# A change to a kernel

A Trainium2 kernel in Tile for eight cores. Each change is traced through the code before it is run; then its result is given, and at the end why.

## The inputs

From the reference program:

~~~python
D_MODEL = 1024
BATCH = 1
SEQ = 512
DEPTH = 2
HEAD_DIM = 64
GRID_W = 64
NA_HEADS = 4
NA_WIN_ROWS = 8
NA_WIN_COLS = 16
DIL_HEADS = 6
DIL_PATTERNS = ((128, 1), (512, 4), (2048, 16))
DIL_Q_BLOCK = 128
CONV_CH = 384
CONV_WIDTH = 31
ROPE_THETA = 10000.0
NORM_EPS = 1e-6
NEG_INF = -1e30
NA_W = NA_HEADS * HEAD_DIM
DIL_W = DIL_HEADS * HEAD_DIM
D_MIX = NA_W + DIL_W + CONV_CH
D_IN = 4 * NA_W + 4 * DIL_W + 3 * CONV_CH
kernel_name = "hybrid_na_dilated_conformer_block"
_drawn_inputs = setup_float32
def setup_float32(seed: int = 0) -> dict:
    key = jax.random.key(0)
    ks = jax.random.split(key, 13)
    f32 = jnp.float32
    x = jax.random.normal(ks[0], (BATCH, SEQ, D_MODEL), f32)
    norm_g = 1.0 + 0.01 * jax.random.normal(ks[1], (DEPTH, D_MODEL), f32)
    w_in = jax.random.normal(ks[2], (DEPTH, D_MODEL, D_IN), f32) * D_MODEL ** -0.5
    na_rpb = 0.02 * jax.random.normal(ks[3], (DEPTH, NA_HEADS, 2 * NA_WIN_ROWS - 1, 2 * NA_WIN_COLS - 1), f32)
    conv_w = jax.random.normal(ks[4], (DEPTH, CONV_WIDTH, CONV_CH), f32) * CONV_WIDTH ** -0.5
    conv_b = 0.01 * jax.random.normal(ks[5], (DEPTH, CONV_CH), f32)
    conv_ln_g = 1.0 + 0.01 * jax.random.normal(ks[6], (DEPTH, CONV_CH), f32)
    conv_ln_b = 0.01 * jax.random.normal(ks[7], (DEPTH, CONV_CH), f32)
    pw_w = jax.random.normal(ks[8], (DEPTH, CONV_CH, CONV_CH), f32) * CONV_CH ** -0.5
    pw_b = 0.01 * jax.random.normal(ks[9], (DEPTH, CONV_CH), f32)
    w_out = jax.random.normal(ks[10], (DEPTH, D_MIX, D_MODEL), f32) * D_MIX ** -0.5
    final_g = 1.0 + 0.01 * jax.random.normal(ks[11], (D_MODEL,), f32)
    return {"x": x, "norm_g": norm_g, "w_in": w_in, "na_rpb": na_rpb, "conv_w": conv_w,
            "conv_b": conv_b, "conv_ln_g": conv_ln_g, "conv_ln_b": conv_ln_b, "pw_w": pw_w,
            "pw_b": pw_b, "w_out": w_out, "final_g": final_g}
def setup_float32(seed=0):
    import zlib
    import numpy as np
    out = dict(_drawn_inputs(seed))
    spreads = {}
    factors = {'norm_g': 8.0,
     'na_rpb': 8.0,
     'conv_b': 8.0,
     'conv_ln_g': 8.0,
     'conv_ln_b': 8.0,
     'pw_b': 8.0,
     'final_g': 5.652}
    for name, (base, spread) in spreads.items():
        noise = np.random.default_rng([zlib.crc32(name.encode()), seed]).standard_normal(out[name].shape)
        drawn = base * np.exp(spread * noise) if base else spread * noise
        out[name] = __import__('jax').numpy.asarray(drawn.astype(out[name].dtype))
    for name, factor in factors.items():
        out[name] = (out[name] * factor).astype(out[name].dtype)
    return out
def setup_inputs():
    return {k: jnp.asarray(v).astype(jnp.bfloat16) for k, v in setup_float32(0).items()}
~~~

## The kernel

This version passes the check below. Parts that the changes do not touch are left out, as marked.

~~~python
import numpy as np
import ml_dtypes
import concourse.bass as bass
from concourse import mybir
from concourse.replica_groups import get_cc_xor_peer_info
BF = mybir.dt.bfloat16
F32 = mybir.dt.float32
F32R = mybir.dt.float32r
HF = mybir.dt.float16
AF = mybir.ActivationFunctionType
ALU = mybir.AluOpType
AX = mybir.AxisListType
G8 = [list(range(8))]
NEG = -1e30
EPS = 1e-6
UNIT = float(np.log(2.0) / 53)
D, S, HD = 1024, 512, 64
TOK = 64
ORDER = ("""
ABa QKa ho QKb entC ABb t1 t2 CG thb u2b u2a fp0 thg fp1 cgb cga GK Bt1 Bt0 mix ks2 bsh SH qf ks1
conv kf:A qst thf thsh gs gsh S3 cv1:A S1 cv2:A A3 qsm S0 qsf sendC S2 A0 Ss E3 Z0 A1 E0 Z1 waitC R3
entY Z2 E1 A2 T3 R0 mu C3:A R1 T0 csq T1 E2 C0:V Z3 cgm C1:A ss R2 resA vt:A As T2 V0 ms C2:V Es pow
V1 V3 dg V2 Rs rb yf Ts pwb W2 yn Cs:A sendY yg Vs tny W1 ysh act sendS pw waitY resB yc out1 waitS
yk4 out2 out3a out3b
""".split(), """
QKa ho QKb GK entC t2 t1 CG ks1 ks2 mix thg thf SH kf:V ABa thsh cga qf qst cgb ABb gs gsh S2 thb S3
A2 S0 Z0 u2a E2 qsm u2b Z1 A3 qsf conv A0 E3 R2 E0 R3 Ss R0 cv1:A S1 cv2:A Z2 A1 sendC Z3 As E1 T2
T3 vt:V waitC Es T0 entY R1 mu C0:V T1 csq resA C2:A Rs ss C3:V C1:A Ts V0 ms Cs:V V2 pow V3 cgm V1
dg Vs yf rb W1 yn sendY ysh yg W2 sendS tny waitY act resB pwb waitS pw yk4 out1 yc out2 out3a out3b
""".split())
TB = (0, 1, 2)
BANK = (
    dict(zab=0, zqk=1, zcg=2, fp0=3, fp1=4, zgk=5, qmp=6, zsh=1, cps=0, S3=2, S1=4, qsm=3, S0=6,
         S2=5, Ss=1, zv=0, P3=3, mu=2, P0=6, P1=4, ss=5, xo=3, P2=6, rb=2, Ps=4, pwp=0, w2=1, w1=5),
    dict(zqk=0, zgk=1, zcg=2, qmp=3, zsh=4, zab=5, S2=6, S3=0, S0=3, zv=2, qsm=1, cps=4, Ss=6,
         S1=5, P2=1, P3=0, P0=3, mu=4, P1=5, xo=6, ss=2, Ps=3, rb=1, w1=5, w2=0, pwp=2),
)
def input_shard_spec():
    every = ("core_a", "core_b", "hbm")
    return {
        "x": (None, every, None),
        "conv_w": (None, None, every),
    }
def _tables():
    bf = ml_dtypes.bfloat16
    ident = np.eye(128, dtype=np.float32)
    mix = np.zeros((128, 128), np.float32)
    for d in range(64):
        sw = (d + 32) % 64
        mix[d, d] = 1
        mix[64 + sw, d] = 1
        mix[sw, 64 + d] = 1
        mix[64 + d, 64 + d] = 1
    pair = np.zeros((128, 128), np.float32)
    for p in range(128):
        pair[p, p] = 1
        pair[p, (p + 64) % 128] = 1
    idb = np.zeros((128, 48), np.float32)
    for c in range(48):
# ... lines 60 to 84 left out
    na = np.tile(np.where(win, 0.0, 7.6e31), (2, 16)).astype(bf)
# ... lines 86 to 91 left out
def kernel(tc, ins, outs):
# ... lines 93 to 100 left out
    rpbs = nc.dram_tensor("rpbs", [2, 640], BF)
    out = outs[0][0]
    V, A, P_, T = nc.vector, nc.scalar, nc.gpsimd, nc.tensor
# ... lines 104 to 106 left out
    with sbp as sb, wkp as wk, psp as ps, tc.manual_schedule():
        def psum(b, name="pz"):
            return ps.tile([128, S], F32, name=name, tag=f"b{b}", bufs=1)
        x_own = sb.tile([64, D], BF, name="x_own")
        nc.sync.dma_start(x_own[:], ins["x"][0])
        cst = sb.tile([128, 688], BF, name="cst")
        nc.sync.dma_start(cst[:], consts_d[:])
        ident, mix, pair, idb = cst[:, 0:128], cst[:, 128:256], cst[:, 256:384], cst[:, 384:432]
        flip = cst[:, 432:560]
        rts = sb.tile([64, 2, S], F32, name="rts")
        gT = sb.tile([128, 2, 8], BF, name="gT")
        act0 = sb.tile([1, 2], F32, name="act0")
        V.memset(act0[:], 0.0)
        A.activation(act0[:, 0:1], act0[:, 1:2], AF.Square)
        with nc.allow_non_contiguous_dma(reason="small vectors"):
            A.dma_start(gT[:], ins["norm_g"].rearrange("l (p m) -> p l m", p=128))
        sel = sb.tile([128, 4], F32, name="sel")
        wd = [sb.tile([31, 48], BF, name=f"wd{l}") for l in range(2)]
        A.dma_start(wd[0][:], ins["conv_w"][0])
        A.dma_start(rts[:], rot_d[:])
        W = []
        for l in range(2):
            W.append(dict(
                qk=sb.tile([128, 8, 128], BF, name=f"wqk{l}"),
                gk=sb.tile([128, 8, 128], BF, name=f"wgk{l}"),
                v=sb.tile([128, 8, 128], BF, name=f"wv{l}"),
                sh=sb.tile([128, 8, 128], BF, name=f"wsh{l}"),
                ab=sb.tile([128, 8, 112], BF, name=f"wab{l}"),
                cg=sb.tile([128, 8, 64], BF, name=f"wcg{l}"),
                wo=sb.tile([128, 8, D], BF, name=f"wo{l}"),
                pw=sb.tile([128, 3, 384], BF, name=f"wpw{l}"),
            ))
            P_.memset(W[l]["ab"][:, :, 48:64], 0.0)
            P_.memset(W[l]["cg"][:, :, 48:64], 0.0)
        hi = pid // 4
        blk = pid % 4
        def fullcol(jj):
            return bass.ds(pid * 64 + hi * (768 + 128 * jj) + 256 * jj, 64)
        def shcol(jj):
            return bass.ds(hi * 64 + (1024 + 256 + 384 * jj), 64)
        def load(l, *names, eng=nc.sync):
            wi = ins["w_in"][l].rearrange("(p m) c -> p m c", p=128)
            w = W[l]
            wo = ins["w_out"][l]
            for n in names:
                cols = dict(qk=(fullcol(0), fullcol(1)), gk=(fullcol(3), shcol(1)), v=(fullcol(2), shcol(2)),
                            sh=(shcol(0), shcol(3))).get(n)
                if cols:
                    eng.dma_start(w[n][:, :, 0:64], wi[:, :, cols[0]])
                    eng.dma_start(w[n][:, :, 64:128], wi[:, :, cols[1]])
                elif n == "ab":
                    nc.sync.dma_start(w["ab"][:, :, 0:48], wi[:, :, bass.ds(pid * 48 + 2560, 48)])
                    nc.sync.dma_start(w["ab"][:, :, 64:112], wi[:, :, bass.ds(pid * 48 + 2944, 48)])
                elif n == "cg":
                    nc.sync.dma_start(w["cg"][:, :, 0:48], wi[:, :, bass.ds(pid * 48 + 3328, 48)])
                elif n == "pw":
                    nc.sync.dma_start(w["pw"][:], ins["pw_w"][l].rearrange("(p j) n -> p j n", p=128))
                elif n == "wo0":
                    nc.sync.dma_start(w["wo"][:, 4, :], wo[512:640, :])
                elif n == "wo1":
                    nc.sync.dma_start(w["wo"][:, 5:8, :], wo[640:1024, :].rearrange("(p j) d -> p j d", p=128))
                elif n == "wo2":
                    nc.sync.dma_start(w["wo"][:, 0:4, :], wo[0:512, :].rearrange("(p k) d -> p k d", p=128))
                elif n == "rg":
                    src = rpbs[l:l + 1, :]
                    ap = bass.AP(tensor=src.tensor, offset=src.offset + 80 - 79, ap=[[1, 64], [31, 17], [1, 64]])
                    nc.sync.dma_start(rg[l][:], ap)
                elif n == "prm":
                    with nc.allow_non_contiguous_dma(reason="small vectors"):
                        for i, nm in enumerate(("conv_ln_g", "conv_ln_b")):
                            nc.sync.dma_start(prm_b[:, :, i, :], ins[nm].rearrange("l (p j) -> p l j", p=128))
                    nc.sync.dma_start(pbr[:], ins["pw_b"][:, :].unsqueeze(0))
                elif n == "cb":
                    with nc.allow_non_contiguous_dma(reason="small vectors"):
                        for r0 in (0, 64):
                            nc.sync.dma_start(cbb[r0:r0 + 48, :],
                                              ins["conv_b"][:, bass.ds(pid * 48, 48)].rearrange("l c -> c l"))
                elif n == "cm":
                    nc.sync.dma_start(cm[:], cm_d[bass.ds(pid * 128, 128)])
                elif n == "bst":
                    nc.sync.dma_start(bst[:], bst_d[bass.ds(pid * 128, 128)])
                elif n == "fg":
                    for hh in range(2):
                        nc.sync.dma_start(fgb[64 * hh:64 * hh + 64, :],
                                          ins["final_g"][512 * hh:512 * hh + 512].unsqueeze(0).to_broadcast([64, 512]))
                elif n == "sel":
                    nc.sync.dma_start(sel[:], sel_d[bass.ds(pid * 128, 128)])
                elif n == "wd1":
                    nc.sync.dma_start(wd[1][:], ins["conv_w"][1])
                else:
                    raise KeyError(n)
        zpad = sb.tile([2, 2, 80], BF, name="zpad")
        prm_b = sb.tile([128, 2, 2, 3], BF, name="prm_b")
        prm = sb.tile([128, 2, 2, 3], F32, name="prm")
        pbr = sb.tile([1, 2, 384], BF, name="pbr")
        cbb = sb.tile([112, 2], BF, name="cbb")
        cbv = sb.tile([112, 2], F32, name="cbv")
        rt = sb.tile([128, 2, S], F32, name="rt")
        rtq = sb.tile([64, 2, 128], F32, name="rtq")
        cm = sb.tile([128, 1024], BF, name="cm")
        bst = sb.tile([128, S], BF, name="bst")
        bsh = sb.tile([128, S], F32, name="bsh")
        rg = [sb.tile([64, 17, 64], BF, name=f"rg{l}") for l in range(2)]
        Bt = [sb.tile([128, 1024], F32, name=f"Bt{l}") for l in range(2)]
        fgb = sb.tile([128, S], BF, name="fgb")
        fall = [sb.tile([128, 8, 256], BF, name=f"fall{i}") for i in range(2)]
        gate = sb.tile([1, 8], HF, name="gate")
        gate_d = nc.dram_tensor("gate_d", [1, 8], HF)
        ngate = [0]
        def hold(src):
            g = ngate[0]
            ngate[0] += 1
            P_.tensor_copy(gate[:, g:g + 1], src)
            nc.sync.dma_start(gate_d[:, g:g + 1], gate[:, g:g + 1])
        V.memset(zpad[:], 0.0)
        onesh = sb.tile([128, 128], HF, name="onesh")
        V.memset(onesh[:], 1.0)
        onesw = sb.tile([128, S], HF, name="onesw")
        V.memset(onesw[:], 1.0)
        load(0, "sel", "qk", "ab")
        nc.sync.dma_start(bass.AP(tensor=rpbs.tensor if hasattr(rpbs, "tensor") else rpbs, offset=0,
                                  ap=[[640, 2], [545, 2], [1, 80]]), zpad[:])
        mhalf = sb.tile([128, 1], F32, name="mhalf")
        V.memset(mhalf[:], -0.5)
        ones = sb.tile([128, 128], BF, name="ones")
        V.memset(ones[:], 1.0)
        twos = sb.tile([1, 64], BF, name="twos")
        V.memset(twos[:], 2.0)
        cN = sb.tile([128, 128], HF, name="cN")
        V.memset(cN[:], -1.0)
        cA = sb.tile([128, 128], HF, name="cA")
        P_.memset(cbb[:], 0.0)
        onesf = sb.tile([64, 128], F32, name="onesf")
        V.memset(onesf[:], 1.0)
        u2 = [sb.tile([112, 272], HF, name=f"u2{l}") for l in range(2)]
        wqt = [sb.tile([128, 2, 16], BF, name=f"wqt{l}") for l in range(2)]
        Wc = [sb.tile([112, 16, 112], BF, name=f"wc{l}") for l in range(2)]
        for l in range(2):
            V.memset(u2[l][:], 0.0)
            V.memset(wqt[l][:], 0.0)
            V.memset(Wc[l][:, :, 48:64], 0.0)
        def warm_up(n):
            if not n:
                return
            warm = psum(6)
            for i in range(n):
                T.matmul(warm[:], onesh[:], onesw[:], start=True, stop=True)
        warm_up(5)
        gTf = sb.tile([128, 2, 8], F32, name="gTf")
        identf = sb.tile([64, 64], F32, name="identf")
        xs = wk.tile([64, 4], F32, name="xs")
        xsq = wk.tile([64, D], BF, name="xsq")
        A.activation(xsq[:, 0:512], x_own[:, 0:512], AF.Square, accum_out=xs[:, 0:1])
        V.tensor_tensor_reduce(xsq[:, 512:1024], x_own[:, 512:1024], x_own[:, 512:1024], 1.0, 0.0,
                               ALU.mult, ALU.add, xs[:, 1:2])
        V.tensor_scalar(xs[:, 2:3], xs[:, 0:1], xs[:, 1:2], EPS * D, ALU.add, ALU.add)
        P_.tensor_tensor(xs[:, 3:4], xs[:, 2:3], mhalf[0:64, :], ALU.pow)
        V.tensor_scalar(identf[:], ident[0:64, 0:64], float(D) ** 0.5, None, ALU.mult)
        V.tensor_copy(gTf[:], gT[:])
        xn = psum("o")[:].rearrange("p (m t) -> p m t", m=8)
        for m in range(8):
            T.matmul(xn[:, m, :], x_own[:, m::8], ident[0:64, 0:64], start=True, stop=True)
        warm_up(3)
        xg0 = wk.tile([128, 8, 64], F32, name="xg")
        V.tensor_tensor(xg0[:], xn, gTf[:, 0, :].unsqueeze(2).to_broadcast([128, 8, 64]), ALU.mult)
        pairf = sb.tile([128, 128], F32, name="pairf")
        P_.tensor_copy(pairf[:], pair)
        identh = sb.tile([128, 128], HF, name="identh")
        A.copy(identh[:], ident)
        mixr = sb.tile([128, 128], F32R, name="mixr")
        A.copy(mixr[:], mix)
        swapr = sb.tile([128, 128], F32R, name="swapr")
        A.copy(swapr[:], cst[:, 560:688])
        identr = sb.tile([128, 128], F32R, name="identr")
        halves = [slice(0, 4), slice(4, 8)]
        def new_h(l):
            return sb.tile([128, 8, 8, 64], HF, name=f"h{l}")
        def gather_h(cc, h, mine):
            for i, ms_ in enumerate(halves):
                cc.remote_dma_broadcast_einops(h[:, ms_], mine[:, ms_], remote_sem=cc.sems[i],
                                               repeat="R p m t -> S p m R t")
            hold(mine[0:1, 4, 0:1])
            for i, ms_ in enumerate(halves):
                cc.wait_inc(cc.sems[i], 16, acquire=[h[:, ms_]])
        flips = sb.tile([64, 64], BF, name="flips")
        def wc_mm(l):
            wtp = psum(5)
            T.matmul(wtp[0:48, 0:31], wd[l][:], ident[0:31, 0:31], start=True, stop=True)
            return wtp
        def build_wc(l, wtp):
            wtp = wtp[0:48]
            q = wqt[l]
            V.tensor_scalar(q[0:48, 0, :], wtp[:, 0:31:2], 0.5, None, ALU.mult)
            V.tensor_scalar(q[64:112, 0, 0:15], wtp[:, 1:31:2], 0.5, None, ALU.mult)
            V.tensor_scalar(q[0:48, 1, 1:16], wtp[:, 1:31:2], 0.5, None, ALU.mult)
            V.tensor_scalar(q[64:112, 1, :], wtp[:, 0:31:2], 0.5, None, ALU.mult)
            for p in range(2):
                V.tensor_tensor(Wc[l][:, :, 64 * p:64 * p + 48],
                                               idb[0:112].unsqueeze(1).to_broadcast([112, 16, 48]),
                                               q[0:112, p, :].unsqueeze(2).to_broadcast([112, 16, 48]), ALU.mult)
        def bias_mm(l, hh, b):
            fp = psum(b, "fp")
            for half in range(2):
                r0 = 8 * hh + 1 - half
                T.matmul(fp[64 * half:64 * half + 64, :], flips[:],
                         rg[l][:, r0:r0 + 8, :].rearrange("p a b -> p (a b)"), start=True, stop=True)
            return fp
        def bias_add(l, hh, fp):
            c5 = slice(512 * hh, 512 * hh + 512)
            V.scalar_tensor_tensor(Bt[l][:, c5], cm[:, c5], UNIT, fp[:], ALU.mult, ALU.add)
        def sum_rows(src, b):
            ss = psum(b, "ss")
            for i, a in enumerate(src):
                T.matmul(ss[0:64, 0:1], a, ones[:, 0:1], start=(i == 0), stop=(i == len(src) - 1))
            return ss
        def rstd(ss, n, ms):
            V.tensor_scalar(ms[:, 0:1], ss[0:64, 0:1], EPS * n, None, ALU.add)
        def rpow(ms):
            P_.tensor_tensor(ms[:, 1:2], ms[:, 0:1], mhalf[0:64, :], ALU.pow)
        def rdiag(ms, k=1.0):
            dg = wk.tile([64, 64], F32, name="dg")
            V.tensor_scalar(dg[:], identf[:], ms[:, 1:2], k, ALU.mult, ALU.mult)
            return dg
        def rbcast(dg, b):
            rb = psum(b, "rb")
            T.matmul(rb[:, 0:64], onesf[:], dg[:], start=True, stop=True)
            return rb
        rb = rbcast(rdiag(xs[:, 2:4]), 6)
        mine0 = wk.tile([128, 8, 64], HF, name="mine0")
        for ms_ in halves:
# ... lines 337 to 354 left out
        for l in range(2):
            w = W[l]
            hf = h[:].rearrange("p m r t -> p m (r t)")
            def zmm(z, wt, ms_):
                for m in ms_:
                    T.matmul(z, wt[:, m, :], hf[:, m, :], start=(m == 0), stop=(m == 7))
            t1 = wk.tile([128, S], F32R, name="t1")
            t2 = wk.tile([128, S], F32R, name="t2")
            qf = wk.tile([64, S], F32R, name="qf")
            kf = wk.tile([64, S], F32R, name="kf")
            ho = wk.tile([128, 8, 128], HF, name="ho")
            thb = wk.tile([112, S], F32, name="thb")
            thg = wk.tile([128, 256], F32, name="thg")
            csrc = wk.tile([48, 8, 128], HF, name="csrc")
            crec = wk.tile([128, 3, 128], HF, name="crec")
            ccn = wk.tile([128, 3, 64], F32, name="ccn")
            csq = wk.tile([128, 3, 64], BF, name="csq")
            yn = wk.tile([128, 3, 64], F32, name="yn")
            tny = wk.tile([128, 3, 64], F32, name="tny")
            act = wk.tile([128, 3, 64], HF, name="act")
            yc = wk.tile([128, 3, 64], HF, name="yc")
            lms = wk.tile([64, 2], F32, name="lms")
            ks = wk.tile([128, S], F32R, name="ks")
            qst = wk.tile([128, 128], F32R, name="qst")
            qsf = wk.tile([128, 128], F32R, name="qsf")
            thf = wk.tile([64, S], F32, name="thf")
            gs = wk.tile([64, S], F32, name="gs")
            thsh = wk.tile([128, 128], F32, name="thsh")
            gsh = wk.tile([64, 128], F32, name="gsh")
            vt = wk.tile([128, 4, 128], HF, name="vt")
            yf = wk.tile([64, 8, 64], HF, name="yf")
            yr = wk.tile([128, 4, 64], HF, name="yr")
            ysh = wk.tile([64, 128], HF, name="ysh")
            yshr = wk.tile([64, 8, 128], HF, name="yshr")
            yk4 = wk.tile([128, 64], HF, name="yk4")
            o = psum("o")
            P = {}
            X = {}
            def bk(n):
                if n not in P:
                    P[n] = psum(BANK[l][n], n)
                return P[n]
            def cp(e, out_, in_):
                if e == "A":
                    A.copy(out_, in_)
                else:
                    V.tensor_copy(out_, in_)
            def gated(out_, th, z):
                V.scalar_tensor_tensor(out_, th, 1.0, z, ALU.add, ALU.mult)
            def lnb(i):
                return prm[:, l, i, :].unsqueeze(2).to_broadcast([128, 3, 64])
            def st_Z(t):
                for m in range(8):
                    T.matmul(bk("zv")[:, 128 * t:128 * t + 128], hf[:, m, 128 * t:128 * t + 128], w["v"][:, m, :],
                             start=(m == 0), stop=(m == 7))
            def st_CG():
                for m in range(8):
                    for hh in range(2):
                        T.matmul(bk("zcg")[64 * hh:64 * hh + 64, 0:256], w["cg"][:, m, :],
                                 hf[:, m, 256 * hh:256 * hh + 256], start=(m == 0), stop=(m == 7))
            def st_cg(hh):
                rows = slice(64 * hh, 64 * hh + 48)
                gated(csrc[:, 4 * hh:4 * hh + 4, 64:128], thg[rows, :].rearrange("p (s t) -> p s t", t=64),
                      bk("zcg")[rows, 0:256].rearrange("p (s t) -> p s t", t=64))
            def st_conv():
                for jj in range(16):
                    T.matmul(bk("cps")[0:112, 0:256], Wc[l][:, jj, :], u2[l][:, jj:jj + 256],
                             start=(jj == 0), stop=(jj == 15))
            def st_cv(e, ph):
                y = bk("cps")[64 * ph:64 * ph + 48, 0:256].rearrange("p (s t) -> p s t", t=32)
                b = cbv[64 * ph:64 * ph + 48, l:l + 1]
                if e == "A":
                    A.activation(csrc[:, :, ph:64:2], y, AF.Identity, bias=b)
                else:
                    V.tensor_scalar(csrc[:, :, ph:64:2], y, b, None, ALU.add)
            def st_SH():
                for m in range(8):
                    T.matmul(bk("zsh")[:, 0:128], w["sh"][:, m, :], ho[:, m, :], start=(m == 0), stop=(m == 7))
            def st_mix():
                T.matmul(bk("qmp")[:], identr[:], t1[:], start=True, stop=False)
                T.matmul(bk("qmp")[:], swapr[:], t2[:], start=False, stop=True)
            def st_qst():
                V.tensor_tensor(qst[0:64, :], bk("zsh")[0:64, 0:128], rtq[:, 0, :], ALU.mult)
                V.tensor_tensor(qst[64:128, :], bk("zsh")[0:64, 0:128], rtq[:, 1, :], ALU.mult)
            def q_of(u):
                return qsf[:] if u == "s" else qf[:, 128 * int(u):128 * int(u) + 128]
            def st_S(u):
                T.matmul(bk("S" + u)[:], q_of(u), ks[:] if u == "s" else kf[:], start=True, stop=True)
            def st_A(u):
                bias = bsh[:] if u == "s" else Bt[l][:, 448 - 128 * int(u):960 - 128 * int(u)]
                X["sc" + u] = wk.tile([128, S], F32, name="sc", bufs=3)
                X["st" + u] = wk.tile([128, 4], F32, name="st", bufs=6)
                V.tensor_tensor_reduce(X["sc" + u][:], bk("S" + u)[:], bias, 1.0, 3e38, ALU.add, ALU.min,
                                       X["st" + u][:, 1:2])
            def st_E(u):
                st = X["st" + u]
                X["pr" + u] = wk.tile([128, S], HF, name="pr", bufs=5)
                A.activation(X["pr" + u][:], X["sc" + u][:], AF.Exp, bias=st[:, 1:2], scale=-1.0, accum_out=st[:, 2:3])
            def st_R(u):
                st = X["st" + u]
                V.reciprocal(st[:, 3:4], st[:, 2:3])
                X["dg" + u] = wk.tile([128, 128], HF, name="dgn", bufs=5)
                V.tensor_scalar(X["dg" + u][:], identh[:], st[:, 3:4], 0.5, ALU.mult, ALU.mult)
            def st_T(u):
                for t in range(4):
                    T.matmul(bk("P" + u)[:, 128 * t:128 * t + 128], X["pr" + u][:, 128 * t:128 * t + 128],
                             X["dg" + u][:], start=True, stop=True)
            def st_C(e, u):
                X["pT" + u] = wk.tile([128, S], HF, name="pT", bufs=5)
                cp(e, X["pT" + u][:], bk("P" + u)[:])
            def st_V(u):
                v0 = 64 if u == "s" else 0
                oT = o[64:128, 0:128] if u == "s" else o[0:64, 128 * int(u):128 * int(u) + 128]
                for t in range(4):
                    T.matmul(oT, vt[:, t, v0:v0 + 64], X["pT" + u][:, 128 * t:128 * t + 128],
                             start=(t == 0), stop=(t == 3))
            def enter(outs_, n):
                X["cc"] = cc = tc.collective(replica_groups=G8, shared_outs=outs_, sems=n)
                X["c"] = cc.__enter__()
            def leave():
                X["cc"].__exit__(None, None, None)
            def st_sendC():
                cc = X["c"]
                cc.remote_dma_broadcast_einops(
                    crec[:], csrc[:],
                    remote_sem=cc.sems[0], rearrange="R (i j) S f -> S (R i) j f", sizes={"i": 16, "j": 3})
                hold(csrc[0:1, 0, 0:1])
                load(l, "wo1", "wo2")
                if l == 0:
                    P_.tensor_copy(prm[:], prm_b[:])
            def st_waitC():
                X["c"].wait_inc(X["c"].sems[0], 16, acquire=[crec[:]])
                leave()
            def st_sendY():
                cc = X["c"]
                cc.remote_dma_broadcast_einops(
                    yr[:], yf[:],
                    remote_sem=cc.sems[0], rearrange="R (i k) S t -> S (R i) k t", sizes={"i": 16, "k": 4})
            def st_sendS():
                cc = X["c"]
                cc.remote_dma_broadcast_einops(yshr[:], ysh[:], remote_sem=cc.sems[1], repeat="R p t -> S p R t")
                if l == 0:
                    hold(ysh[0:1, 0:1])
                    load(1, "rg", "qk", "ab", "gk", "cg")
            def st_waitY():
                X["c"].wait_inc(X["c"].sems[0], 16, acquire=[yr[:]])
            def st_waitS():
                X["c"].wait_inc(X["c"].sems[1], 16, acquire=[yshr[:]])
                leave()
            def st_yk4():
                yfl = yshr[:].rearrange("p r t -> p (r t)")
                P_.tensor_copy(yk4[0:64, :], yfl[:, bass.ds(pid * 64, 64)])
                P_.tensor_copy(yk4[64:128, :], yfl[:, bass.ds(pid * 64 + 512, 64)])
                if l == 0:
                    X["h"] = new_h(1)
                    enter([X["h"][:]], 2)
                else:
                    enter([f[:] for f in fall], 4)
            def st_ho():
                P_.tensor_copy(ho[:], hf[:, :, bass.ds(blk * 128, 128)])
                if l == 0:
                    P_.tensor_copy(cbv[:], cbb[:])
                else:
                    for f in fall:
                        P_.memset(f[:], 0.0)
            def j3(z):
                return z[:, 0:192].rearrange("p (j t) -> p j t", j=3)
            def st_mu():
                for jo in range(3):
                    for jj in range(3):
                        T.matmul(bk("mu")[:, 64 * jo:64 * jo + 64], (cA if jj == jo else cN)[:], crec[:, jj, 0:64],
                                 start=(jj == 0), stop=(jj == 2))
            def st_pwb():
                for jo in range(3):
                    T.matmul(bk("pwp")[:, 64 * jo:64 * jo + 64], pbr[0:1, l, jo::3], twos[:], start=jo == 0, stop=False,
                             skip_group_check=True)
            def st_pw():
                for jo in range(3):
                    for jj in range(3):
                        T.matmul(bk("pwp")[:, 64 * jo:64 * jo + 64], w["pw"][:, jj, jo::3], act[:, jj, :],
                                 start=False, stop=(jj == 2), skip_group_check=True)
            def st_res(b):
                z = bk("xo") if b == 0 else P.setdefault("xoB", psum("o", "xoB"))
                if l == 0:
                    for m in range(4):
                        T.matmul(z[:, 64 * m:64 * m + 64], x_own[:, 4 * b + m::8], ident[0:64, 0:64], start=m == 0,
                                 stop=False, skip_group_check=True)
                else:
                    for hh in range(2):
                        rows = slice(64 * hh, 64 * hh + 64)
                        first = True
                        for xx in (xhi, xlo):
                            for m in range(8):
                                T.matmul(z[rows, m:256:8], xx[:, m, :],
                                         ident[:, 64 * hh + 32 * b:64 * hh + 32 * b + 32], start=first, stop=False,
                                         skip_group_check=True)
                                first = False
            def st_bsh():
                P_.tensor_copy(rtq[:], rts[:, :, bass.ds(blk * 128, 128)])
                P_.tensor_scalar(bsh[:], bst[:], UNIT, None, ALU.mult)
            def yt(k):
                return yr[:, k, :] if k < 4 else yk4[:] if k == 4 else yc[:, k - 5, :]
            def st_out(ks_, bs=range(2)):
                for b in bs:
                    z = P["xoB" if b else "xo"]
                    if l == 0:
                        for m in range(4):
                            for k in ks_:
                                T.matmul(z[:, 64 * m:64 * m + 64], w["wo"][:, k, 4 * b + m::8], yt(k), start=False,
                                         stop=k == 7, skip_group_check=True)
                    else:
                        for k in ks_:
                            for hh in range(2):
                                c0 = 512 * hh + 256 * b
                                T.matmul(z[64 * hh:64 * hh + 64, 0:256], yt(k), w["wo"][:, k, c0:c0 + 256],
                                         start=False, stop=(k == 7), skip_group_check=True)
            steps = dict(
                QKa=lambda: zmm(bk("zqk")[:], w["qk"], range(4)), QKb=lambda: zmm(bk("zqk")[:], w["qk"], range(4, 8)),
                ABa=lambda: zmm(bk("zab")[0:112], w["ab"], range(4)),
                ABb=lambda: zmm(bk("zab")[0:112], w["ab"], range(4, 8)),
                GK=lambda: zmm(bk("zgk")[:], w["gk"], range(8)), CG=st_CG, SH=st_SH, mix=st_mix, conv=st_conv,
                t1=lambda: V.tensor_tensor(t1[:], bk("zqk")[:], rt[:, 0, :], ALU.mult),
                t2=lambda: V.tensor_tensor(t2[:], bk("zqk")[:], rt[:, 1, :], ALU.mult),
                ho=st_ho,
                qf=lambda: A.activation(qf[:], bk("qmp")[0:64, :], AF.Copy, scale=-0.125),
                kf=lambda e: cp(e, kf[:], bk("qmp")[64:128, :]),
                thb=lambda: A.activation(thb[64:112, :], bk("zab")[64:112, :], AF.Tanh, scale=0.5),
                u2a=lambda: gated(u2[l][0:48, 8:264], thb[64:112, 1::2], bk("zab")[0:48, 1::2]),
                u2b=lambda: gated(u2[l][64:112, 7:263], thb[64:112, 0::2], bk("zab")[0:48, 0::2]),
                thg=lambda: A.activation(thg[:], bk("zcg")[:, 0:256], AF.Tanh, scale=0.5),
                cga=lambda: st_cg(0), cgb=lambda: st_cg(1),
                cv1=lambda e: st_cv(e, 0), cv2=lambda e: st_cv(e, 1),
                qst=st_qst,
                qsm=lambda: T.matmul(bk("qsm")[:, 0:128], mixr[:], qst[:], start=True, stop=True),
                qsf=lambda: A.activation(qsf[:], bk("qsm")[:, 0:128], AF.Copy, scale=-0.125),
                thsh=lambda: A.activation(thsh[64:128, :], bk("zsh")[64:128, 0:128], AF.Tanh, scale=0.5),
                gsh=lambda: gated(gsh[:], thsh[64:128, :], bk("zsh")[64:128, 0:128]),
                ks1=lambda: V.tensor_tensor(ks[0:64, :], bk("zgk")[64:128, :], rts[:, 0, :], ALU.mult),
                ks2=lambda: V.tensor_tensor(ks[64:128, :], bk("zgk")[64:128, :], rts[:, 1, :], ALU.mult),
                thf=lambda: A.activation(thf[:], bk("zgk")[0:64, :], AF.Tanh, scale=0.5),
                gs=lambda: gated(gs[:], thf[:], bk("zgk")[0:64, :]),
                vt=lambda e: cp(e, vt[:].rearrange("p t c -> p (t c)"), bk("zv")[:]),
                sendC=st_sendC, entC=lambda: enter([crec[:]], 1), entY=lambda: enter([yr[:], yshr[:]], 2), waitC=st_waitC, sendY=st_sendY, sendS=st_sendS, waitY=st_waitY, waitS=st_waitS,
                yk4=st_yk4, resA=lambda: st_res(0), resB=lambda: st_res(1), bsh=st_bsh,
                mu=st_mu,
                csq=lambda: A.activation(csq[:], j3(bk("mu")), AF.Square, scale=1.0 / 384),
# ... lines 601 to 604 left out
                cgm=lambda: V.tensor_tensor(ccn[:], j3(bk("mu")), lnb(0), ALU.mult),
                yn=lambda: V.tensor_tensor(yn[:], ccn[:], P["rb"][:, 0:64].unsqueeze(1).to_broadcast([128, 3, 64]),
                                           ALU.mult),
                yg=lambda: V.tensor_tensor(yn[:], yn[:], lnb(1), ALU.add),
                tny=lambda: A.activation(tny[:], yn[:], AF.Tanh, scale=0.5),
                act=lambda: gated(act[:], tny[:], yn[:]), pw=st_pw, pwb=st_pwb,
                yc=lambda: V.scalar_tensor_tensor(yc[:], j3(bk("pwp")), 0.25, crec[:, :, 64:128], ALU.mult, ALU.mult),
                yf=lambda: V.tensor_tensor(yf[:].rearrange("p s t -> p (s t)"), o[0:64, :], gs[:], ALU.mult),
                ysh=lambda: V.tensor_tensor(ysh[:], o[64:128, 0:128], gsh[:], ALU.mult),
                out1=lambda: st_out(range(4)), out2=lambda: st_out((4,)),                 out3a=lambda: st_out((5, 6, 7), (0,)), out3b=lambda: st_out((5, 6, 7), (1,)),
            )
            def st_W(n, i):
                z = bk(n)
                for _ in range(i):
                    T.matmul(z[:], onesh[:], onesw[:], start=True, stop=True)
            steps.update(W1=lambda: st_W("w1", 3), W2=lambda: st_W("w2", 3))
            for hh in range(2):
                steps[f"fp{hh}"] = lambda hh=hh: P.update({f"fp{hh}": bias_mm(l, hh, BANK[l][f"fp{hh}"])})
                steps[f"Bt{hh}"] = lambda hh=hh: bias_add(l, hh, P[f"fp{hh}"])
            for t in range(4):
                steps[f"Z{t}"] = lambda t=t: st_Z(t)
# ... lines 626 to 629 left out
            for name in ORDER[l]:
                n, _, e = name.partition(":")
                if e:
                    steps[n](e)
                else:
                    steps[n]()
            if l == 0:
                x1 = [P[n][:, 0:256].rearrange("p (m t) -> p m t", m=4) for n in ("xo", "xoB")]
                sq = wk.tile([128, 8, 64], BF, name="sq")
                xg = wk.tile([128, 8, 64], F32, name="xg")
                for ms_, x in zip(halves, x1):
                    A.activation(sq[:, ms_], x, AF.Square)
                    V.tensor_tensor(xg[:, ms_], x, gTf[:, 1, ms_].unsqueeze(2).to_broadcast([128, 4, 64]), ALU.mult)
                xms = wk.tile([64, 2], F32, name="xms")
                ss = sum_rows([sq[:, m, :] for m in range(8)], TB[2])
                rstd(ss, D, xms)
                rpow(xms)
                for hh in range(2):
                    P[f"fp{hh}"] = bias_mm(1, hh, TB[hh])
                bias_add(1, 0, P["fp0"])
                rb = rbcast(rdiag(xms), TB[2])
                mine1 = wk.tile([128, 8, 64], HF, name="mine1")
                for ms_ in halves:
                    V.tensor_tensor(mine1[:, ms_], xg[:, ms_], rb[:, 0:64].unsqueeze(1).to_broadcast([128, 4, 64]), ALU.mult)
                h = X["h"]
                gather_h(X["c"], h, mine1)
                leave()
                xhi = sb.tile([128, 8, 64], BF, name="xhi")
                for ms_, x in zip(halves, x1):
                    A.copy(xhi[:, ms_], x)
                xlo = sb.tile([128, 8, 64], BF, name="xlo")
                for ms_, x in zip(halves, x1):
                    V.tensor_tensor(xlo[:, ms_], x, xhi[:, ms_], ALU.subtract)
                bias_add(1, 1, P["fp1"])
                load(1, "sh", "v", "pw", "wo0", "fg")
                wtp = wc_mm(1)
                build_wc(1, wtp)
                warm_up(7)
            else:
                fh = [slice(0, 256), slice(256, 512)]
                xb = [P[n][:, 0:256] for n in ("xo", "xoB")]
                fsq = wk.tile([128, S], BF, name="fsq")
                fst = wk.tile([128, 6], F32, name="fst")
                xf = wk.tile([128, S], F32, name="xf")
                for i in range(2):
                    A.activation(fsq[:, fh[i]], xb[i], AF.Square, accum_out=fst[:, i:i + 1])
                V.tensor_tensor(xf[:, fh[0]], xb[0], fgb[:, fh[0]], ALU.mult)
                fss = psum(TB[2], "fss")
                for i in range(2):
                    T.matmul(fss[:, 0:1], pairf[:], fst[:, i:i + 1], start=(i == 0), stop=(i == 1))
                V.tensor_scalar(fst[:, 2:3], fss[:, 0:1], 1.0 / D, EPS, ALU.mult, ALU.add)
                P_.tensor_tensor(fst[:, 3:4], fst[:, 2:3], mhalf[:, 0:1], ALU.pow)
                V.tensor_tensor(xf[:, fh[1]], xb[1], fgb[:, fh[1]], ALU.mult)
                fo = [wk.tile([128, 256], BF, name=f"fo{i}") for i in range(2)]
                V.tensor_scalar(fo[0][:], xf[:, fh[0]], fst[:, 3:4], None, ALU.mult)
                A.activation(fo[1][:], xf[:, fh[1]], AF.Copy, scale=fst[:, 3:4])
                pieces = [(i, hh) for i in range(2) for hh in range(2)]
                cc = X["c"]
                for arm in tc.SwitchCoreId([mybir.EngineType.Pool], n=128):
                    r = arm.logical % 8
                    to = get_cc_xor_peer_info(arm.logical, r)
                    for k, (i, hh) in enumerate(pieces):
                        rows = slice(64 * hh, 64 * hh + 64)
                        cc.remote_dma(fall[i][rows, r, :], fo[i][rows], remote_sem=cc.sems[k], pid=to.peer_pid,
                                      routing_id=to.peer_routing_id, dma_engine_mask=to.peer_dma_mask)
                    if r == 0:
                        n = sum(get_cc_xor_peer_info(arm.logical + k, k).peer_dma_mask.bit_count()
                                for k in range(8))
                        for k, (i, hh) in enumerate(pieces):
                            cc.wait_inc(cc.sems[k], n, acquire=[fall[i][64 * hh:64 * hh + 64]])
                leave()
                for i, hh in pieces:
                    eng = nc.sync if hh else nc.scalar
                    c0 = 512 * hh + 256 * i
                    eng.dma_start(out[:, c0:c0 + 256].rearrange("(r t) f -> t r f", r=8),
                                  fall[i][64 * hh:64 * hh + 64])
~~~

## The check

Each version is built for the chip and then run in the instruction-level simulator with its race detector on. The run must end, and the outputs must be finite and agree with the reference within bounds. A version can fail by a data race, a semaphore race, a deadlock, NaN or inf, wrong values, a read of memory that it has not written, or a refusal by the build. The simulator fills memory that was never written with NaN and refuses most reads of bytes that still belong to an earlier tile. Tile gives a tile its slot at its first write; tiles of one tag take their slots in the order in which the code first writes them, while other ready work may be reordered; a deadlock over slots is found when the kernel is built.

## Change 1, to the kernel above

~~~diff
--- before.py
+++ after.py
@@ -17,21 +17,21 @@
 D, S, HD = 1024, 512, 64
 TOK = 64
 ORDER = ("""
-ABa QKa ho QKb entC ABb t1 t2 CG thb u2b u2a fp0 thg fp1 cgb cga GK Bt1 Bt0 mix ks2 bsh SH qf ks1
-conv kf:A qst thf thsh gs gsh S3 cv1:A S1 cv2:A A3 qsm S0 qsf sendC S2 A0 Ss E3 Z0 A1 E0 Z1 waitC R3
-entY Z2 E1 A2 T3 R0 mu C3:A R1 T0 csq T1 E2 C0:V Z3 cgm C1:A ss R2 resA vt:A As T2 V0 ms C2:V Es pow
-V1 V3 dg V2 Rs rb yf Ts pwb W2 yn Cs:A sendY yg Vs tny W1 ysh act sendS pw waitY resB yc out1 waitS
+ABa QKa ho ABb entC QKb thb u2b CG t1 t2 fp0 thg u2a mix Bt0 fp1 kf:A cga conv cgb qf Bt1 bsh SH
+cv2:A cv1:A S3 thsh S1 A3 S2 GK sendC qst E3 A1 R3 E1 waitC entY A2 T3 ks2 mu C3:A S0 R1 E2 Z0 A0 T1
+thf R2 Z1 E0 ks1 qsm T2 Z2 C1:A R0 qsf Z3 gs C2:A Ss csq gsh T0 vt:A As ss resA C0:A V2 ms cgm Es V1
+pow V0 V3 dg Rs rb yf pwb Ts W1 yn Cs:A sendY yg tny Vs W2 ysh act sendS pw waitY resB out1 yc waitS
 yk4 out2 out3a out3b
 """.split(), """
-QKa ho QKb GK entC t2 t1 CG ks1 ks2 mix thg thf SH kf:V ABa thsh cga qf qst cgb ABb gs gsh S2 thb S3
-A2 S0 Z0 u2a E2 qsm u2b Z1 A3 qsf conv A0 E3 R2 E0 R3 Ss R0 cv1:A S1 cv2:A Z2 A1 sendC Z3 As E1 T2
-T3 vt:V waitC Es T0 entY R1 mu C0:V T1 csq resA C2:A Rs ss C3:V C1:A Ts V0 ms Cs:V V2 pow V3 cgm V1
+QKa ho QKb GK entC t2 t1 CG ks2 ks1 mix thg thf SH kf:V ABa thsh cgb qf qst cga ABb gs gsh S2 thb S3
+A2 S0 Z0 u2a E2 qsm u2b Z1 A3 qsf conv A0 E3 R2 E0 R3 Ss R0 cv2:A S1 cv1:A Z2 A1 sendC Z3 As E1 T2
+T3 vt:V waitC Es T0 entY R1 mu C0:V T1 csq resA C2:A Rs ss V0 C3:V C1:A Ts ms V2 Cs:V pow V3 V1 cgm
 dg Vs yf rb W1 yn sendY ysh yg W2 sendS tny waitY act resB pwb waitS pw yk4 out1 yc out2 out3a out3b
 """.split())
-TB = (0, 1, 2)
+TB = (0, 1, 2, 3)
 BANK = (
-    dict(zab=0, zqk=1, zcg=2, fp0=3, fp1=4, zgk=5, qmp=6, zsh=1, cps=0, S3=2, S1=4, qsm=3, S0=6,
-         S2=5, Ss=1, zv=0, P3=3, mu=2, P0=6, P1=4, ss=5, xo=3, P2=6, rb=2, Ps=4, pwp=0, w2=1, w1=5),
+    dict(zab=0, zqk=1, zcg=2, fp0=3, qmp=4, fp1=5, cps=6, zsh=1, S3=0, S1=3, S2=2, zgk=4, P3=5,
+         mu=6, S0=0, zv=3, P1=2, qsm=5, P2=0, Ss=2, P0=5, ss=0, xo=4, rb=1, pwp=3, Ps=2, w1=0, w2=5),
     dict(zqk=0, zgk=1, zcg=2, qmp=3, zsh=4, zab=5, S2=6, S3=0, S0=3, zv=2, qsm=1, cps=4, Ss=6,
          S1=5, P2=1, P3=0, P0=3, mu=4, P1=5, xo=6, ss=2, Ps=3, rb=1, w1=5, w2=0, pwp=2),
 )
@@ -114,12 +114,12 @@
         ident, mix, pair, idb = cst[:, 0:128], cst[:, 128:256], cst[:, 256:384], cst[:, 384:432]
         flip = cst[:, 432:560]
         rts = sb.tile([64, 2, S], F32, name="rts")
-        gT = sb.tile([128, 2, 8], BF, name="gT")
+        gT = sb.tile([16, 128], BF, name="gT")
         act0 = sb.tile([1, 2], F32, name="act0")
         V.memset(act0[:], 0.0)
         A.activation(act0[:, 0:1], act0[:, 1:2], AF.Square)
         with nc.allow_non_contiguous_dma(reason="small vectors"):
-            A.dma_start(gT[:], ins["norm_g"].rearrange("l (p m) -> p l m", p=128))
+            A.dma_start(gT[:], ins["norm_g"].rearrange("l (m p) -> (l m) p", p=128))
         sel = sb.tile([128, 4], F32, name="sel")
         wd = [sb.tile([31, 48], BF, name=f"wd{l}") for l in range(2)]
         A.dma_start(wd[0][:], ins["conv_w"][0])
@@ -145,7 +145,7 @@
         def shcol(jj):
             return bass.ds(hi * 64 + (1024 + 256 + 384 * jj), 64)
         def load(l, *names, eng=nc.sync):
-            wi = ins["w_in"][l].rearrange("(p m) c -> p m c", p=128)
+            wi = ins["w_in"][l].rearrange("(m p) c -> p m c", p=128)
             w = W[l]
             wo = ins["w_out"][l]
             for n in names:
@@ -262,10 +262,13 @@
         V.tensor_scalar(xs[:, 2:3], xs[:, 0:1], xs[:, 1:2], EPS * D, ALU.add, ALU.add)
         P_.tensor_tensor(xs[:, 3:4], xs[:, 2:3], mhalf[0:64, :], ALU.pow)
         V.tensor_scalar(identf[:], ident[0:64, 0:64], float(D) ** 0.5, None, ALU.mult)
-        V.tensor_copy(gTf[:], gT[:])
+        gp = psum(5)
+        T.matmul(gp[:, 0:16], gT[:], ident[0:16, 0:16], start=True, stop=True)
+        V.tensor_copy(gTf[:, 0, :], gp[:, 0:8])
+        V.tensor_scalar(gTf[:, 1, :], gp[:, 8:16], 1.0 / 64, None, ALU.mult)
         xn = psum("o")[:].rearrange("p (m t) -> p m t", m=8)
         for m in range(8):
-            T.matmul(xn[:, m, :], x_own[:, m::8], ident[0:64, 0:64], start=True, stop=True)
+            T.matmul(xn[:, m, :], x_own[:, 128 * m:128 * m + 128], ident[0:64, 0:64], start=True, stop=True)
         warm_up(3)
         xg0 = wk.tile([128, 8, 64], F32, name="xg")
         V.tensor_tensor(xg0[:], xn, gTf[:, 0, :].unsqueeze(2).to_broadcast([128, 8, 64]), ALU.mult)
@@ -535,20 +538,15 @@
                                  start=False, stop=(jj == 2), skip_group_check=True)
             def st_res(b):
                 z = bk("xo") if b == 0 else P.setdefault("xoB", psum("o", "xoB"))
+                c = slice(256 * b, 256 * b + 256)
                 if l == 0:
-                    for m in range(4):
-                        T.matmul(z[:, 64 * m:64 * m + 64], x_own[:, 4 * b + m::8], ident[0:64, 0:64], start=m == 0,
-                                 stop=False, skip_group_check=True)
+                    for hh in range(2):
+                        T.matmul(z[64 * hh:64 * hh + 64, 0:256], ident[0:64, 0:64],
+                                 x_own[:, 512 * hh + c.start:512 * hh + c.stop], start=True, stop=False,
+                                 skip_group_check=True)
                 else:
-                    for hh in range(2):
-                        rows = slice(64 * hh, 64 * hh + 64)
-                        first = True
-                        for xx in (xhi, xlo):
-                            for m in range(8):
-                                T.matmul(z[rows, m:256:8], xx[:, m, :],
-                                         ident[:, 64 * hh + 32 * b:64 * hh + 32 * b + 32], start=first, stop=False,
-                                         skip_group_check=True)
-                                first = False
+                    T.matmul(z[:, 0:256], ident, xhi[:, c], start=True, stop=False, skip_group_check=True)
+                    T.matmul(z[:, 0:256], ident, xlo[:, c], start=False, stop=False, skip_group_check=True)
             def st_bsh():
                 P_.tensor_copy(rtq[:], rts[:, :, bass.ds(blk * 128, 128)])
                 P_.tensor_scalar(bsh[:], bst[:], UNIT, None, ALU.mult)
@@ -557,17 +555,11 @@
             def st_out(ks_, bs=range(2)):
                 for b in bs:
                     z = P["xoB" if b else "xo"]
-                    if l == 0:
-                        for m in range(4):
-                            for k in ks_:
-                                T.matmul(z[:, 64 * m:64 * m + 64], w["wo"][:, k, 4 * b + m::8], yt(k), start=False,
-                                         stop=k == 7, skip_group_check=True)
-                    else:
-                        for k in ks_:
-                            for hh in range(2):
-                                c0 = 512 * hh + 256 * b
-                                T.matmul(z[64 * hh:64 * hh + 64, 0:256], yt(k), w["wo"][:, k, c0:c0 + 256],
-                                         start=False, stop=(k == 7), skip_group_check=True)
+                    for k in ks_:
+                        for hh in range(2):
+                            c0 = 512 * hh + 256 * b
+                            T.matmul(z[64 * hh:64 * hh + 64, 0:256], yt(k), w["wo"][:, k, c0:c0 + 256],
+                                     start=False, stop=(k == 7), skip_group_check=True)
             steps = dict(
                 QKa=lambda: zmm(bk("zqk")[:], w["qk"], range(4)), QKb=lambda: zmm(bk("zqk")[:], w["qk"], range(4, 8)),
                 ABa=lambda: zmm(bk("zab")[0:112], w["ab"], range(4)),
@@ -633,52 +625,51 @@
                     steps[n](e)
                 else:
                     steps[n]()
+            fh = [slice(0, 256), slice(256, 512)]
+            xb = [P[n][:, 0:256] for n in ("xo", "xoB")]
+            fsq = wk.tile([128, S], BF, name="fsq")
+            fst = wk.tile([128, 6], F32, name="fst")
+            xf = wk.tile([128, S], F32, name="xf")
+            for i in range(2):
+                A.activation(fsq[:, fh[i]], xb[i], AF.Square, accum_out=fst[:, i:i + 1])
             if l == 0:
-                x1 = [P[n][:, 0:256].rearrange("p (m t) -> p m t", m=4) for n in ("xo", "xoB")]
-                sq = wk.tile([128, 8, 64], BF, name="sq")
-                xg = wk.tile([128, 8, 64], F32, name="xg")
-                for ms_, x in zip(halves, x1):
-                    A.activation(sq[:, ms_], x, AF.Square)
-                    V.tensor_tensor(xg[:, ms_], x, gTf[:, 1, ms_].unsqueeze(2).to_broadcast([128, 4, 64]), ALU.mult)
-                xms = wk.tile([64, 2], F32, name="xms")
-                ss = sum_rows([sq[:, m, :] for m in range(8)], TB[2])
-                rstd(ss, D, xms)
-                rpow(xms)
+                xhi = sb.tile([128, S], BF, name="xhi")
+                xlo = sb.tile([128, S], BF, name="xlo")
+                for i in range(2):
+                    A.copy(xhi[:, fh[i]], xb[i])
+                V.tensor_tensor(xlo[:, fh[0]], xb[0], xhi[:, fh[0]], ALU.subtract)
+            else:
+                V.tensor_tensor(xf[:, fh[0]], xb[0], fgb[:, fh[0]], ALU.mult)
+            fss = psum(TB[2], "fss")
+            for i in range(2):
+                T.matmul(fss[:, 0:1], pairf[:], fst[:, i:i + 1], start=(i == 0), stop=(i == 1))
+            V.tensor_scalar(fst[:, 2:3], fss[:, 0:1], 1.0 / D, EPS, ALU.mult, ALU.add)
+            P_.tensor_tensor(fst[:, 3:4], fst[:, 2:3], mhalf[:, 0:1], ALU.pow)
+            if l == 0:
                 for hh in range(2):
                     P[f"fp{hh}"] = bias_mm(1, hh, TB[hh])
-                bias_add(1, 0, P["fp0"])
-                rb = rbcast(rdiag(xms), TB[2])
+                V.tensor_tensor(xlo[:, fh[1]], xb[1], xhi[:, fh[1]], ALU.subtract)
+                dgx = wk.tile([128, 64], HF, name="dgx")
+                V.tensor_scalar(dgx[:], pair[:, 0:64], fst[:, 3:4], 64.0, ALU.mult, ALU.mult)
+                xt = psum(TB[3], "xt")[:].rearrange("p (m t) -> p m t", m=8)
+                for m in range(8):
+                    rows = slice(64 * (m // 4), 64 * (m // 4) + 64)
+                    for i, xx in enumerate((xhi, xlo)):
+                        T.matmul(xt[:, m, :], xx[rows, 128 * (m % 4):128 * (m % 4) + 128], dgx[rows, :],
+                                 start=(i == 0), stop=(i == 1))
                 mine1 = wk.tile([128, 8, 64], HF, name="mine1")
                 for ms_ in halves:
-                    V.tensor_tensor(mine1[:, ms_], xg[:, ms_], rb[:, 0:64].unsqueeze(1).to_broadcast([128, 4, 64]), ALU.mult)
+                    V.tensor_tensor(mine1[:, ms_], xt[:, ms_], gTf[:, 1, ms_].unsqueeze(2).to_broadcast([128, 4, 64]), ALU.mult)
                 h = X["h"]
                 gather_h(X["c"], h, mine1)
                 leave()
-                xhi = sb.tile([128, 8, 64], BF, name="xhi")
-                for ms_, x in zip(halves, x1):
-                    A.copy(xhi[:, ms_], x)
-                xlo = sb.tile([128, 8, 64], BF, name="xlo")
-                for ms_, x in zip(halves, x1):
-                    V.tensor_tensor(xlo[:, ms_], x, xhi[:, ms_], ALU.subtract)
-                bias_add(1, 1, P["fp1"])
+                for hh in range(2):
+                    bias_add(1, hh, P[f"fp{hh}"])
                 load(1, "sh", "v", "pw", "wo0", "fg")
                 wtp = wc_mm(1)
                 build_wc(1, wtp)
                 warm_up(7)
             else:
-                fh = [slice(0, 256), slice(256, 512)]
-                xb = [P[n][:, 0:256] for n in ("xo", "xoB")]
-                fsq = wk.tile([128, S], BF, name="fsq")
-                fst = wk.tile([128, 6], F32, name="fst")
-                xf = wk.tile([128, S], F32, name="xf")
-                for i in range(2):
-                    A.activation(fsq[:, fh[i]], xb[i], AF.Square, accum_out=fst[:, i:i + 1])
-                V.tensor_tensor(xf[:, fh[0]], xb[0], fgb[:, fh[0]], ALU.mult)
-                fss = psum(TB[2], "fss")
-                for i in range(2):
-                    T.matmul(fss[:, 0:1], pairf[:], fst[:, i:i + 1], start=(i == 0), stop=(i == 1))
-                V.tensor_scalar(fst[:, 2:3], fss[:, 0:1], 1.0 / D, EPS, ALU.mult, ALU.add)
-                P_.tensor_tensor(fst[:, 3:4], fst[:, 2:3], mhalf[:, 0:1], ALU.pow)
                 V.tensor_tensor(xf[:, fh[1]], xb[1], fgb[:, fh[1]], ALU.mult)
                 fo = [wk.tile([128, 256], BF, name=f"fo{i}") for i in range(2)]
                 V.tensor_scalar(fo[0][:], xf[:, fh[0]], fst[:, 3:4], None, ALU.mult)
~~~

### Trace

1. Hunks in diff order.
 - ORDER for both layers; TB gains a fourth entry, bank 3; BANK[0] is rewritten.
 - `gT` becomes [16,128], with a new DMA view.
 - `wi` becomes `(m p)`.
 - `gp = psum(5)`, a transpose of `gT`, and two writes of `gTf`, row 1 scaled by 1/64.
 - `xn` takes contiguous columns of `x_own`.
 - `st_res`: layer 0 token-major; layer 1 uses full-width `xhi`, `xlo`.
 - `st_out`: one form for both layers.
 - Tail: `fsq/fst/xf` shared, `xhi/xlo` are [128,S], new `dgx`, new `xt` in TB[3], both `bias_add` calls now after the gather.

2. Feature numbering. `xn[:, m, :]` now holds features 128m+p, and `wi` as `(m p) c -> p m c` puts row 128m+p at [p,m]. For norm_g, strides l=1024 and m=128 merge to 16 rows of 128. `gT` stationary (K=16, M=128) with `ident[0:16,0:16]` gives gp[p, 8l+m]. Columns 0:8 go to layer 0 and 8:16 to layer 1. Both sides agree on m=0, 3 and 7. `gTf` is fully written by its two V instructions before `xg0`. Both gp operands are bf16 in SBUF and V evacuates PSUM, which is legal.

3. Layer 0 banks, with each engine in program order.
 - b0: zab, S3, S0, P2, ss, w1. `thb/u2b/u2a` precede S3, A3 precedes S0, A0 precedes T2, C2 precedes ss, ms precedes W1.
 - b1: zqk, zsh, rb. t1 and t2 precede SH; thsh, qst and gsh precede rb.
 - b2: zcg, S2, P1, Ss, Ps. cgb precedes S2, A2 precedes T1, C1 precedes Ss, As precedes Ts.
 - b3: fp0, S1, zv, pwp. Bt0, A1 and vt precede each successor.
 - b4: qmp, zgk, xo. kf and qf precede GK; ks2, thf, ks1 and gs precede resA.
 - b5: fp1, P3, qsm, P0, w2. Bt1, C3, qsf and C0 precede each successor.
 - b6: cps, mu. cv2 and cv1 precede mu.
 No bank waits on a later reader, so no cycle arises here.

4. Could a step read an operand produced later in the order? T3 follows E3 and R3; T1 follows E1 and R1; T2 follows E2 and R2; T0 follows E0 and R0; Ts follows Es and Rs. Ss follows ks2, ks1 and qsf. V2, V1, V0 and V3 follow their copies and vt. `sc` has 3 slots: A0 is the fourth and needs E3, which is earlier; As is the fifth and needs E1. In layer 1, V0 moves ahead of C3 but still follows `C0:V` and `vt:V`; V3 follows `C3:V` and V1 follows `C1:A`. The collective order stays sendC, waitC, entY.

5. `st_res` and `st_out` in layer 0. For b=0, hh=1, the moving operand is `x_own[:, 512:768]`, landing on z[64:128, 0:256]; for b=1, hh=0 it is 256:512. `st_out` uses c0 = 512*hh + 256*b, the same map. Does the second `start=True` clear the first half? The Trainium skill's PSUM page says a clear covers the bank times the quadrants written; partitions 0-63 and 64-127 are separate quadrants, so it does not. Both use row partitions 0:64 and differ only in column tile, which that page permits in one bank.

6. Layer 1 residual. `xhi[64*hh+t, 256*b+f]` comes from xb[b], so it holds column 512*hh+256*b+f. A full `ident` with `xhi[:, c]`, then `xlo[:, c]`, yields the same map, and the first matmul sets bits on all 128 partitions. `xhi` and `xlo` are assigned in the layer 0 tail, before layer 1's resA.

7. Norm scale in the tail. Square sums reach fst[:,0:2] and `pairf` adds partitions p and p+64, giving the token's full sum. 1/D, EPS and the power -0.5 give rstd. `pair[:, 0:64]` has ones at p=t and p=t+64, so `dgx` is 64*rstd on both diagonals. The 64 cancels against the 1/64 in `gTf[:, 1, :]`. fp16 range is ample, with rstd at or below order 1. bf16 stationary against fp16 moving is the pairing that `zmm` also has.

8. Tail banks: fp0 b0, fp1 b1, fss b2, xt b3. Their layer 0 predecessors are w1, rb, Ps and pwp, whose last readers (none for w1, then yn, Cs, yc) are earlier. xo is b4 and xoB is bank "o", so neither overlaps xt. fp0 and fp1 stay held until the late `bias_add` calls, which sit on V before layer 1's QKa and GK want b0 and b1. No cycle.

9. The `xt` loop:
 `rows = slice(64 * (m // 4), 64 * (m // 4) + 64)`
 `T.matmul(xt[:, m, :], xx[rows, ...], dgx[rows, :], start=(i == 0), stop=(i == 1))`.
 - m=0: K=64 on partitions 0:64, xt columns 0:64, i=0 with start and i=1 adding.
 - m=3: rows 0:64, columns 192:256.
 - m=4: rows 64:128, `xx` columns 0:128, xt columns 256:320.
 - m=7: rows 64:128, columns 448:512.
 The values are right: m=4 is feature 512. Each start clears bits only, after the preceding group has ended, so no sum is lost.

10. Are m=3's last matmul and m=4's first kept apart? Operands starting at partition 0 and at partition 64 with K=64 use different row tiles. All eight m write the one tile `xt`, 128*8*64 fp32, which is 2 KiB per partition: exactly bank 3, all four quadrants. The skill's TensorE page says matmuls in distinct row groups run concurrently, starting about 4 ns apart. Its PSUM page says different row tiles cannot access one bank at the same time, that software must synchronise them, and that such writes raise a collision even at disjoint columns, with 4 or more columns per matmul; here there are 64.

11. Does any line order them? Between m=3, i=1 and m=4, i=0 the loop prints no other T instruction. Both are on T, and Tile gives two TensorE instructions queue order only, which is not enough across row tiles. Their start and end order does not stop their streams overlapping. The operands do not help: `xhi`, `xlo[:, fh[0]]` and `dgx` are ready by then, and both halves of `dgx` come from a single V instruction. m=4 reads `xx[64:128, 0:128]`, already needed by earlier trips' tiles. Nothing separates the pair.

12. Is this shape present elsewhere? `bias_mm` and the layer 0 `st_res` start at partition 0; `pwb` has K=1 at partition 0 and is followed by K=128. Only the `xt` loop pairs row tiles 0 and 64 in one bank.

13. Remaining places. `xf` in layer 0 is created but neither written nor read. Lines 337-354 and 601-604 are left out; nothing above rests on them. `xhi/xlo` keep 1 KiB each, so space growth is small.

14. Weighing. Addressing, scaling, bank hand-over and step order close. The fault followed through is the row-tile overlap at m=3 to m=4 in bank 3, met in the layer 0 tail on every schedule, since T runs these back to back. It is a PSUM bank conflict between two unordered writes. The remaining doubt is whether the simulator's detector models row-tile overlap. The forecast is a failure by data race.

Verdict before the run: it fails with a data race (chance of passing: 32 in 100).

### Result

The version failed with a data race.

~~~text
concourse.bass_interp.WorkerRaceCondition: Worker process crashed during simulation: 1 (exit code 1), 2 (exit code 1), 3 (exit code 1), 4 (exit code 1), 5 (exit code 1), 6 (exit code 1), 7 (exit code 1), 8 (exit code 1)
Worker 1 raised bass_rust.PsumBankConflict: PSUM bank conflict (core 0): PE WRITE(xt_725) and the earlier PE WRITE(xt_725) both use PSUM bank 6, partitions 0-31, and nothing orders them: the earlier instruction is PE instruction #502 and engine PE is only synchronized with PE instructions through #478. PSUM collision: two Tensor Engine matmuls from different row tiles (stationary operands at SBUF partitions 0 and 64, tiling mode 64x128) write the same PSUM bank quadrant (partitions 0-127 and 0-127) without ordering. The PE array runs different row tiles of one tiling mode concurrently; on trn2 [cut]
Prior Instruction I-733 :  PE Matmult out=[dt.float32@xt_725_set+192:[[512, 128], [1, 64]]] in=[dt.float16@dgx_723_set:[[64, 64], [1, 64]], dt.bfloat16@xlo_707_set+384:[[512, 64], [1, 128]]] start_tensor_calc=False stop_tensor_calc=True tile_size=(64, 128) tile_position=(0, 0) ldweights=False  layer=timed_kernel
Current Instruction I-734 :  PE Matmult out=[dt.float32@xt_725_set+256:[[512, 128], [1, 64]]] in=[dt.float16@dgx_723_set+4096:[[64, 64], [1, 64]], dt.bfloat16@xhi_706_set+32768:[[512, 64], [1, 128]]] start_tensor_calc=True stop_tensor_calc=False tile_size=(64, 128) tile_position=(64, 0) ldweights=False  layer=timed_kernel
Prior Instruction Traceback:
File "kernel.py", line 658, in kernel
T.matmul(xt[:, m, :], xx[rows, 128 * (m % 4):128 * (m % 4) + 128], dgx[rows, :],
Current Instruction Traceback:
File "kernel.py", line 658, in
~~~

## Trying a fix

Steps 9 to 11 found this fault. I-733 is m=3, i=1 (`xlo` at +384, position (0, 0), `xt` at +192); I-734 is m=4, i=0 (position (64, 0), `xt` at +256). A repair needs one row tile: K=128 with a diagonal that is zero in the other half.

~~~diff
--- before.py
+++ after.py
@@ -650,11 +650,11 @@
                     P[f"fp{hh}"] = bias_mm(1, hh, TB[hh])
                 V.tensor_tensor(xlo[:, fh[1]], xb[1], xhi[:, fh[1]], ALU.subtract)
-                dgx = wk.tile([128, 64], HF, name="dgx")
-                V.tensor_scalar(dgx[:], pair[:, 0:64], fst[:, 3:4], 64.0, ALU.mult, ALU.mult)
+                dgx = wk.tile([128, 128], HF, name="dgx")
+                V.tensor_scalar(dgx[:], ident, fst[:, 3:4], 64.0, ALU.mult, ALU.mult)
                 xt = psum(TB[3], "xt")[:].rearrange("p (m t) -> p m t", m=8)
                 for m in range(8):
-                    rows = slice(64 * (m // 4), 64 * (m // 4) + 64)
+                    c0 = 64 * (m // 4)
                     for i, xx in enumerate((xhi, xlo)):
-                        T.matmul(xt[:, m, :], xx[rows, 128 * (m % 4):128 * (m % 4) + 128], dgx[rows, :],
+                        T.matmul(xt[:, m, :], xx[:, 128 * (m % 4):128 * (m % 4) + 128], dgx[:, c0:c0 + 64],
                                  start=(i == 0), stop=(i == 1))
                 mine1 = wk.tile([128, 8, 64], HF, name="mine1")
~~~

All sixteen `xt` matmuls now contract over partitions 0 to 127, so they share one row tile and queue order suffices. Columns 0:64 of `dgx` select rows 0:64 and columns 64:128 select rows 64:128, so m=4 still receives feature 512. Zeros meet only finite, written values. `dgx` grows by 128 bytes per partition. The main risk is a second fault in layer 1, which the stopped run may not have reached; a pass is likely. Chance of passing: 85 in 100.

The patched version passed the check.

The pass confirms that K=128 contraction removes the row-tile overlap, and that layer 1 holds no second fault that this check finds; the patched version was not run on a chip. The patch cures the fault. It gives up the K=64 row tiles and their possible overlap, and keeps the rest of the change. "A repair needs one row tile" is too narrow: one PSUM bank per row tile would satisfy the rule too.

## Why change 1 failed

The Trainium skill's PSUM page decides it: different row tiles may not access one PSUM bank at the same time, and software must order them; queue order on TensorE does not. Before the change, the printed K=64 matmuls all took their operands from partition 0. On trn2 the skill reports error 1004 for such writes at 4 or more columns per matmul, so the failing version would be expected to end with it; this kernel on a chip: not run.

The trace in hindsight. Steps 9 to 11 decided it: they picked the pair of matmuls that the message names, and the missing order between them.

Step 10 is false in "exactly bank 3": 3 is the pool tag `b3`; the message puts `xt` in PSUM bank 6. Steps 1 and 14 also say "bank 3". The argument, one tile in one bank, is unaffected.

The PSUM page reports the disjoint columns of step 10 for two different engines; for row tiles the message shows them, with columns 192:256 and 256:320. Step 11's "already needed by earlier trips' tiles" is false for rows 64:128 of `xx`, which no earlier trip of the loop reads.

Step 14's doubt, whether the detector models row tiles, is settled: it does. Lines 337 to 354, 601 to 604 and 626 to 629 are left out, so the "only" of step 12 covers printed code. Step 13 omits the last of these, and its "nothing above rests on them" is false: step 3 uses `ss`, `ms` and `rb`, whose step definitions are not printed.

To carry over. When a change slices matmul operands by partition range (for example K=64 at partitions 0 and 64), check that different row tiles write different PSUM banks, or that a synchronisation stands between their writes; program order on TensorE and disjoint columns do not separate them.
